# Four-bank transposes for the GLA half of the layer-0 out-projection, and new positions for the DVE panel work in the last FFN group and the PLE gate loop

A Trainium2 kernel in raw Bass, reviewed for correctness before it was run.

## The reference

~~~python
import jax, jax.numpy as jnp
from jax import lax
import numpy as np
D_MODEL = 2048
BATCH = 1
SEQ = 256
DEPTH = 2
PLE_DIM = 256
ROPE_THETA = 10000.0
NORM_EPS = 1e-6
Q_BLOCK = 128
NEG = -1e30
FORCE = 1e6
GLA_HEADS = 8
GLA_DK = 64
GLA_DV = 128
GLA_GATE_RANK = 16
GLA_TAU = 16.0
GLA_CHUNK = 64
MLA_HEADS = 8
MLA_Q_RANK = 512
MLA_KV_RANK = 512
MLA_NOPE = 128
MLA_ROPE = 64
MLA_V = 128
NSA_HEADS = 16
NSA_KV_GROUPS = 4
NSA_HPG = NSA_HEADS // NSA_KV_GROUPS
NSA_HEAD_DIM = 128
NSA_CMP_LEN = 32
NSA_CMP_STRIDE = 16
NSA_SEL_LEN = 64
NSA_SEL_TOPK = 16
NSA_WINDOW = 512
NSA_SEL_QCHUNK = 32
FFN_HIDDEN = -(-8 * D_MODEL // (3 * 256)) * 256
AB_SPLITS = (GLA_HEADS * GLA_DK, GLA_HEADS * GLA_DK, GLA_HEADS * GLA_DV, GLA_HEADS * GLA_DV,
             GLA_GATE_RANK, MLA_Q_RANK, MLA_KV_RANK, MLA_ROPE)
AB_IN = sum(AB_SPLITS)
AB_MIX = GLA_HEADS * GLA_DV + MLA_HEADS * MLA_V
NSA_KV_W = NSA_KV_GROUPS * NSA_HEAD_DIM
NSA_SPLITS = (NSA_HEADS * NSA_HEAD_DIM,) + (NSA_KV_W,) * 6 + (3 * NSA_HEADS,)
NSA_IN = sum(NSA_SPLITS)
NSA_MIX = NSA_HEADS * NSA_HEAD_DIM
kernel_name = "hybrid_gla_mla_nsa_sandwich_ple"
def split_cols(z, widths):
    out, off = [], 0
    for w in widths:
        out.append(z[..., off:off + w])
        off += w
    return out
def rms_norm(x, w):
    xf = x.astype(jnp.float32)
    y = xf * lax.rsqrt(jnp.mean(xf * xf, axis=-1, keepdims=True) + NORM_EPS)
    return (y * w.astype(jnp.float32)).astype(x.dtype)
def rope_tables(positions, dim):
    inv = jnp.power(ROPE_THETA, -jnp.arange(0, dim, 2, dtype=jnp.float32) / dim)
    ang = positions.astype(jnp.float32)[..., None] * inv
    return jnp.cos(ang), jnp.sin(ang)
def apply_rope(x, cos, sin):
    half = x.shape[-1] // 2
    xf = x.astype(jnp.float32)
    x1, x2 = xf[..., :half], xf[..., half:]
    return jnp.concatenate([x1 * cos - x2 * sin, x2 * cos + x1 * sin], axis=-1).astype(x.dtype)
def gla_chunked(q, k, v, log_a):
    B, H, S, dk = q.shape
    dv = v.shape[-1]
    L = GLA_CHUNK
    N = S // L
    f32 = jnp.float32
    qf = q.astype(f32).reshape(B, H, N, L, dk) * (dk ** -0.5)
    kf = k.astype(f32).reshape(B, H, N, L, dk)
    vf = v.astype(f32).reshape(B, H, N, L, dv)
    b = jnp.cumsum(log_a.astype(f32).reshape(B, H, N, L, dk), axis=3)
    b_end = b[:, :, :, -1:, :]
    q_dec = qf * jnp.exp(b)
    k_inv = kf * jnp.exp(-b)
    k_end = kf * jnp.exp(b_end - b)
    causal = jnp.tril(jnp.ones((L, L), dtype=bool))
    attn = jnp.where(causal, jnp.einsum('bhnid,bhnjd->bhnij', q_dec, k_inv), 0.0)
    o_intra = jnp.einsum('bhnij,bhnjv->bhniv', attn, vf)
    upd = jnp.einsum('bhnjd,bhnjv->bhndv', k_end, vf)
    decay = jnp.exp(b_end[:, :, :, 0, :])
    def step(state, inp):
        dec, u = inp
        return dec[..., None] * state + u, state
    s0 = jnp.zeros((B, H, dk, dv), f32)
    _, s_prev = lax.scan(step, s0, (jnp.moveaxis(decay, 2, 0), jnp.moveaxis(upd, 2, 0)))
    s_prev = jnp.moveaxis(s_prev, 0, 2)
    o_inter = jnp.einsum('bhnid,bhndv->bhniv', q_dec, s_prev)
    return (o_intra + o_inter).reshape(B, H, S, dv).astype(v.dtype)
def causal_attention_blocks(q, k, v, scale):
    B, H, S, dq = q.shape
    nb = S // Q_BLOCK
    q_b = jnp.moveaxis(q.reshape(B, H, nb, Q_BLOCK, dq), 2, 0)
    kpos = jnp.arange(S)
    def one(args):
        qb, i = args
        s = jnp.einsum('bhqd,bhkd->bhqk', qb, k).astype(jnp.float32) * scale
        qpos = i * Q_BLOCK + jnp.arange(Q_BLOCK)
        s = jnp.where(kpos[None, :] <= qpos[:, None], s, NEG)
        p = jax.nn.softmax(s, axis=-1)
        return jnp.einsum('bhqk,bhkd->bhqd', p.astype(v.dtype), v)
    o = lax.map(one, (q_b, jnp.arange(nb)))
    return jnp.moveaxis(o, 0, 2).reshape(B, H, S, v.shape[-1])
def gla_mla_mixer(h, cos64, sin64, w_in, w_alpha_up, b_alpha, gla_norm_w,
                  q_norm_w, w_uq, kv_norm_w, w_ukv, w_out):
    B, S, _ = h.shape
    z = h @ w_in
    q_g, k_g, v_g, g_g, a_lr, c_q, c_kv, k_r = split_cols(z, AB_SPLITS)
    def heads(t, n):
        return t.reshape(B, S, n, -1).transpose(0, 2, 1, 3)
    log_a = jax.nn.log_sigmoid((a_lr @ w_alpha_up + b_alpha).astype(jnp.float32)) / GLA_TAU
    o_gla = gla_chunked(heads(q_g, GLA_HEADS), heads(k_g, GLA_HEADS), heads(v_g, GLA_HEADS),
                        heads(log_a, GLA_HEADS))
    o_gla = rms_norm(o_gla.transpose(0, 2, 1, 3), gla_norm_w).reshape(B, S, -1) * jax.nn.silu(g_g)
    q = (rms_norm(c_q, q_norm_w) @ w_uq).reshape(B, S, MLA_HEADS, MLA_NOPE + MLA_ROPE).transpose(0, 2, 1, 3)
    kv = (rms_norm(c_kv, kv_norm_w) @ w_ukv).reshape(B, S, MLA_HEADS, MLA_NOPE + MLA_V).transpose(0, 2, 1, 3)
    q_rope = apply_rope(q[..., MLA_NOPE:], cos64[:, None], sin64[:, None])
    k_rope = apply_rope(k_r, cos64, sin64)[:, None]
    qm = jnp.concatenate([q[..., :MLA_NOPE], q_rope], axis=-1)
    km = jnp.concatenate([kv[..., :MLA_NOPE],
                          jnp.broadcast_to(k_rope, (B, MLA_HEADS, S, MLA_ROPE))], axis=-1)
    o_mla = causal_attention_blocks(qm, km, kv[..., MLA_NOPE:], (MLA_NOPE + MLA_ROPE) ** -0.5)
    o_mla = o_mla.transpose(0, 2, 1, 3).reshape(B, S, -1)
    return jnp.concatenate([o_gla, o_mla.astype(o_gla.dtype)], axis=-1) @ w_out
def nsa_compress(t, pos, w1, w2):
    S = t.shape[2]
    nc = (S - NSA_CMP_LEN) // NSA_CMP_STRIDE + 1
    idx = jnp.arange(nc)[:, None] * NSA_CMP_STRIDE + jnp.arange(NSA_CMP_LEN)[None, :]
    blocks = t[:, :, idx, :] + pos
    flat = blocks.reshape(blocks.shape[0], blocks.shape[1], nc, NSA_CMP_LEN * t.shape[-1])
    return jax.nn.gelu(flat @ w1) @ w2
def nsa_compressed_branch(q, kc, vc, cmp_pos, cmp_w1, cmp_w2, scale):
    S = q.shape[3]
    k_cmp = nsa_compress(kc, cmp_pos[0], cmp_w1[0], cmp_w2[0])
    v_cmp = nsa_compress(vc, cmp_pos[1], cmp_w1[1], cmp_w2[1])
    nc = k_cmp.shape[2]
    s = jnp.einsum('bgjsd,bgnd->bgjsn', q, k_cmp).astype(jnp.float32) * scale
    blk_end = jnp.arange(nc) * NSA_CMP_STRIDE + NSA_CMP_LEN - 1
    ok = blk_end[None, :] <= jnp.arange(S)[:, None]
    p = jnp.where(ok, jax.nn.softmax(jnp.where(ok, s, NEG), axis=-1), 0.0)
    o = jnp.einsum('bgjsn,bgnd->bgjsd', p.astype(v_cmp.dtype), v_cmp)
    return o, p
def nsa_select_blocks(p_cmp, S):
    nc = p_cmp.shape[-1]
    ns = S // NSA_SEL_LEN
    c_start = np.arange(nc) * NSA_CMP_STRIDE
    c_end = c_start + NSA_CMP_LEN
    s_start = np.arange(ns) * NSA_SEL_LEN
    s_end = s_start + NSA_SEL_LEN
    overlap = jnp.asarray(((c_start[:, None] < s_end[None, :]) &
                           (c_end[:, None] > s_start[None, :])).astype(np.float32))
    imp = jnp.einsum('bgjsn,nm->bgsm', p_cmp, overlap)
    t = jnp.arange(S)[:, None]
    m = jnp.arange(ns)[None, :]
    causal = m * NSA_SEL_LEN <= t
    cur = t // NSA_SEL_LEN
    forced = (m == 0) | (m == cur) | (m == cur - 1)
    score = jnp.where(causal, jnp.where(forced, FORCE, imp), -FORCE)
    val, idx = lax.top_k(score, min(NSA_SEL_TOPK, ns))
    return idx, val > -0.5 * FORCE
def nsa_selected_branch(q, ks, vs, sel_idx, sel_ok, scale):
    B, G, HG, S, dh = q.shape
    ns = S // NSA_SEL_LEN
    kk = sel_idx.shape[-1]
    Qc = NSA_SEL_QCHUNK
    nq = S // Qc
    k_blocks = ks.reshape(B, G, ns, NSA_SEL_LEN, dh)
    v_blocks = vs.reshape(B, G, ns, NSA_SEL_LEN, dh)
    q_ch = jnp.moveaxis(q.reshape(B, G, HG, nq, Qc, dh), 3, 0)
    i_ch = jnp.moveaxis(sel_idx.reshape(B, G, nq, Qc, kk), 2, 0)
    ok_ch = jnp.moveaxis(sel_ok.reshape(B, G, nq, Qc, kk), 2, 0)
    b_ix = jnp.arange(B)[:, None, None, None]
    g_ix = jnp.arange(G)[None, :, None, None]
    n_keys = kk * NSA_SEL_LEN
    def one(args):
        qc, ic, okc, c = args
        kg = k_blocks[b_ix, g_ix, ic].reshape(B, G, Qc, n_keys, dh)
        vg = v_blocks[b_ix, g_ix, ic].reshape(B, G, Qc, n_keys, dh)
        kpos = ic[..., None] * NSA_SEL_LEN + jnp.arange(NSA_SEL_LEN)
        qpos = c * Qc + jnp.arange(Qc)
        mask = (okc[..., None] & (kpos <= qpos[None, None, :, None, None])).reshape(B, G, Qc, n_keys)
        s = jnp.einsum('bgjqd,bgqkd->bgjqk', qc, kg).astype(jnp.float32) * scale
        p = jax.nn.softmax(jnp.where(mask[:, :, None], s, NEG), axis=-1)
        return jnp.einsum('bgjqk,bgqkd->bgjqd', p.astype(vg.dtype), vg)
    o = lax.map(one, (q_ch, i_ch, ok_ch, jnp.arange(nq)))
    return jnp.moveaxis(o, 0, 3).reshape(B, G, HG, S, dh)
def nsa_window_branch(q, kw, vw, scale):
    B, G, HG, S, dh = q.shape
    nb = S // Q_BLOCK
    span = NSA_WINDOW + Q_BLOCK
    pad = ((0, 0), (0, 0), (NSA_WINDOW, 0), (0, 0))
    k_pad = jnp.pad(kw, pad)
    v_pad = jnp.pad(vw, pad)
    q_b = jnp.moveaxis(q.reshape(B, G, HG, nb, Q_BLOCK, dh), 3, 0)
    def one(args):
        qb, i = args
        start = i * Q_BLOCK
        kb = lax.dynamic_slice_in_dim(k_pad, start, span, axis=2)
        vb = lax.dynamic_slice_in_dim(v_pad, start, span, axis=2)
        kpos = start - NSA_WINDOW + jnp.arange(span)
        qpos = start + jnp.arange(Q_BLOCK)
        mask = ((kpos[None, :] <= qpos[:, None]) & (kpos[None, :] > qpos[:, None] - NSA_WINDOW)
                & (kpos[None, :] >= 0))
        s = jnp.einsum('bgjqd,bgkd->bgjqk', qb, kb).astype(jnp.float32) * scale
        p = jax.nn.softmax(jnp.where(mask, s, NEG), axis=-1)
        return jnp.einsum('bgjqk,bgkd->bgjqd', p.astype(vb.dtype), vb)
    o = lax.map(one, (q_b, jnp.arange(nb)))
    return jnp.moveaxis(o, 0, 3).reshape(B, G, HG, S, dh)
def nsa_mixer(h, cos, sin, w_in, b_gate, cmp_pos, cmp_w1, cmp_w2, w_out):
    B, S, _ = h.shape
    G, HG, dh = NSA_KV_GROUPS, NSA_HPG, NSA_HEAD_DIM
    q, kc, vc, ks, vs, kw, vw, gl = split_cols(h @ w_in, NSA_SPLITS)
    q = apply_rope(q.reshape(B, S, G, HG, dh).transpose(0, 2, 3, 1, 4), cos[:, None, None], sin[:, None, None])
    def kvh(t):
        return t.reshape(B, S, G, dh).transpose(0, 2, 1, 3)
    kc = apply_rope(kvh(kc), cos[:, None], sin[:, None])
    ks = apply_rope(kvh(ks), cos[:, None], sin[:, None])
    kw = apply_rope(kvh(kw), cos[:, None], sin[:, None])
    vc, vs, vw = kvh(vc), kvh(vs), kvh(vw)
    scale = dh ** -0.5
    o_cmp, p_cmp = nsa_compressed_branch(q, kc, vc, cmp_pos, cmp_w1, cmp_w2, scale)
    sel_idx, sel_ok = nsa_select_blocks(p_cmp, S)
    o_sel = nsa_selected_branch(q, ks, vs, sel_idx, sel_ok, scale)
    o_win = nsa_window_branch(q, kw, vw, scale)
    gates = jax.nn.sigmoid((gl + b_gate).astype(jnp.float32)).reshape(B, S, G, HG, 3).transpose(0, 2, 3, 1, 4)
    o = gates[..., 0:1] * o_cmp + gates[..., 1:2] * o_sel + gates[..., 2:3] * o_win
    o = o.transpose(0, 3, 1, 2, 4).reshape(B, S, NSA_MIX).astype(h.dtype)
    return o @ w_out
def swiglu(h, w_gate, w_up, w_down):
    return (jax.nn.silu(h @ w_gate) * (h @ w_up)) @ w_down
def setup_inputs(seed: int = 0) -> dict:
    key = jax.random.key(seed)
    ks = jax.random.split(key, 32)
    f32 = jnp.float32
    NE = (DEPTH + 1) // 2
    NO = DEPTH // 2
    def nrm(k, shape, s):
        return jax.random.normal(k, shape, f32) * s
    def gain(k, shape):
        return 1.0 + 0.05 * jax.random.normal(k, shape, f32)
    return {
        "x": nrm(ks[0], (BATCH, SEQ, D_MODEL), 1.0),
        "p": nrm(ks[1], (DEPTH, BATCH, SEQ, PLE_DIM), 1.0),
        "positions": (jnp.arange(SEQ, dtype=jnp.int32)[None, :]
                      + jax.random.randint(ks[2], (BATCH, 1), 0, 1024, dtype=jnp.int32)),
        "ln_mix_pre": gain(ks[3], (DEPTH, D_MODEL)),
        "ln_mix_post": gain(ks[4], (DEPTH, D_MODEL)),
        "ln_ffn_pre": gain(ks[5], (DEPTH, D_MODEL)),
        "ln_ffn_post": gain(ks[6], (DEPTH, D_MODEL)),
        "ab_w_in": nrm(ks[7], (NE, D_MODEL, AB_IN), D_MODEL ** -0.5),
        "gla_w_alpha_up": nrm(ks[8], (NE, GLA_GATE_RANK, GLA_HEADS * GLA_DK), GLA_GATE_RANK ** -0.5),
        "gla_b_alpha": nrm(ks[9], (NE, GLA_HEADS * GLA_DK), 0.1),
        "gla_norm_w": gain(ks[10], (NE, GLA_DV)),
        "mla_q_norm_w": gain(ks[11], (NE, MLA_Q_RANK)),
        "mla_w_uq": nrm(ks[12], (NE, MLA_Q_RANK, MLA_HEADS * (MLA_NOPE + MLA_ROPE)), MLA_Q_RANK ** -0.5),
        "mla_kv_norm_w": gain(ks[13], (NE, MLA_KV_RANK)),
        "mla_w_ukv": nrm(ks[14], (NE, MLA_KV_RANK, MLA_HEADS * (MLA_NOPE + MLA_V)), MLA_KV_RANK ** -0.5),
        "ab_w_out": nrm(ks[15], (NE, AB_MIX, D_MODEL), AB_MIX ** -0.5),
        "nsa_w_in": nrm(ks[16], (NO, D_MODEL, NSA_IN), D_MODEL ** -0.5),
        "nsa_b_gate": nrm(ks[17], (NO, 3 * NSA_HEADS), 0.1),
        "nsa_cmp_pos": nrm(ks[18], (NO, 2, NSA_CMP_LEN, NSA_HEAD_DIM), 0.1),
        "nsa_cmp_w1": nrm(ks[19], (NO, 2, NSA_CMP_LEN * NSA_HEAD_DIM, NSA_HEAD_DIM),
                          (NSA_CMP_LEN * NSA_HEAD_DIM) ** -0.5),
        "nsa_cmp_w2": nrm(ks[20], (NO, 2, NSA_HEAD_DIM, NSA_HEAD_DIM), NSA_HEAD_DIM ** -0.5),
        "nsa_w_out": nrm(ks[21], (NO, NSA_MIX, D_MODEL), NSA_MIX ** -0.5),
        "ffn_w_gate": nrm(ks[22], (DEPTH, D_MODEL, FFN_HIDDEN), D_MODEL ** -0.5),
        "ffn_w_up": nrm(ks[23], (DEPTH, D_MODEL, FFN_HIDDEN), D_MODEL ** -0.5),
        "ffn_w_down": nrm(ks[24], (DEPTH, FFN_HIDDEN, D_MODEL), FFN_HIDDEN ** -0.5),
        "ple_w_gate": nrm(ks[25], (DEPTH, D_MODEL, D_MODEL), D_MODEL ** -0.5),
        "ple_b_gate": nrm(ks[26], (DEPTH, D_MODEL), 0.01),
        "ple_w_proj": nrm(ks[27], (DEPTH, PLE_DIM, D_MODEL), PLE_DIM ** -0.5),
    }
def reference(x, p, positions, ln_mix_pre, ln_mix_post, ln_ffn_pre, ln_ffn_post,
              ab_w_in, gla_w_alpha_up, gla_b_alpha, gla_norm_w, mla_q_norm_w, mla_w_uq,
              mla_kv_norm_w, mla_w_ukv, ab_w_out,
              nsa_w_in, nsa_b_gate, nsa_cmp_pos, nsa_cmp_w1, nsa_cmp_w2, nsa_w_out,
              ffn_w_gate, ffn_w_up, ffn_w_down, ple_w_gate, ple_b_gate, ple_w_proj):
    cos64, sin64 = rope_tables(positions, MLA_ROPE)
    cos128, sin128 = rope_tables(positions, NSA_HEAD_DIM)
    h = x
    for i in range(DEPTH):
        hn = rms_norm(h, ln_mix_pre[i])
        if i % 2 == 0:
            j = i // 2
            m = gla_mla_mixer(hn, cos64, sin64, ab_w_in[j], gla_w_alpha_up[j], gla_b_alpha[j],
                              gla_norm_w[j], mla_q_norm_w[j], mla_w_uq[j], mla_kv_norm_w[j],
                              mla_w_ukv[j], ab_w_out[j])
        else:
            j = i // 2
            m = nsa_mixer(hn, cos128, sin128, nsa_w_in[j], nsa_b_gate[j], nsa_cmp_pos[j],
                          nsa_cmp_w1[j], nsa_cmp_w2[j], nsa_w_out[j])
        h = h + rms_norm(m, ln_mix_post[i])
        f = swiglu(rms_norm(h, ln_ffn_pre[i]), ffn_w_gate[i], ffn_w_up[i], ffn_w_down[i])
        h = h + rms_norm(f, ln_ffn_post[i])
        gate = jax.nn.sigmoid(h @ ple_w_gate[i] + ple_b_gate[i])
        h = h + gate * (p[i] @ ple_w_proj[i])
    return h
_drawn_inputs = setup_inputs
def setup_inputs(seed=0):
    import zlib
    import numpy as np
    out = dict(_drawn_inputs(seed))
    spreads = {}
    factors = {'mla_q_norm_w': 4.369,
     'mla_kv_norm_w': 2.797,
     'nsa_b_gate': 3.275,
     'ple_b_gate': 44.771,
     'gla_w_alpha_up': 2.961,
     'gla_b_alpha': 6.716,
     'gla_norm_w': 4.79}
    for name, (base, spread) in spreads.items():
        noise = np.random.default_rng([zlib.crc32(name.encode()), seed]).standard_normal(out[name].shape)
        drawn = base * np.exp(spread * noise) if base else spread * noise
        out[name] = __import__('jax').numpy.asarray(drawn.astype(out[name].dtype))
    for name, factor in factors.items():
        out[name] = (out[name] * factor).astype(out[name].dtype)
    return out
~~~

## The kernel before

This version passed the check below.

Parts that the change does not touch are left out, as marked.

~~~python
from contextlib import ExitStack
import numpy as np
import concourse.bass as bass
from concourse import mybir
from concourse.alu_op_type import AluOpType as ALU
F32 = mybir.dt.float32
F32R = mybir.dt.float32r
U32 = mybir.dt.uint32
I32 = mybir.dt.int32
ACT = mybir.ActivationFunctionType
AX = mybir.AxisListType
P = 128
D = 2048
SEQ = 256
NT = SEQ // P
KC = D // P
FFN = 5632
PLE = 256
EPS = 1e-6
NEG = -1e30
TAU = 16.0
CMP_LEN, CMP_STRIDE, NCMP = 32, 16, 15
MLA_SCALE = float((128 + 64) ** -0.5)
NSA_SCALE = float(128 ** -0.5)
GELU_C = float(2.0 * np.sqrt(2.0 / np.pi))
TWO_PI = 6.283185307179586
# ... lines 27 to 29 left out
MAGIC = 12582912.0
PI_IN = 3.1415925
ZC0, ZC1, ZC2, QG, UQN, UQR, UKK, UKV, KG, VG, GG, OUT0 = 0, 1, 2, 3, 4, 6, 7, 9, 11, 12, 14, 16
FFN0 = OUT0 + 8
GROUPS = (4, 4, 3)
FFN_SLOTS = sum(2 * n + 4 for n in GROUPS)
# ... lines 36 to 38 left out
OUTS, FFNS = (OUT0, OUT1), (FFN0, FFN1)
PROJ = tuple(s + 4 for s in OUTS)
GATE = tuple(f + FFN_SLOTS for f in FFNS)
NSLOTS = GATE[1] + 4
W_GT = 48
W_ZC = 1104 // 3
W_VG = (512 + W_GT) // 2
TQ = {}
# ... lines 47 to 51 left out
TQ_END = _n
POW = ["mix0", "cqkv", "gla", "post0", "ffn0", "fpost0", "mix1", "post1", "ffn1", "fpost1"]
POW_W = {"mix0": 2, "cqkv": 4, "gla": 16}
def ffn_base(layer, g):
    return FFNS[layer] + sum(2 * n + 4 for n in GROUPS[:g])
MLA_STEPS = 4
NSA_STEPS = 16
MLA_AT = {(UKV + 2, 1): 0, (UKV + 2, 3): 1, (UKV + 3, 1): 2, (UKV + 3, 3): 3, (UKV + 4, 1): 4, (UKV + 4, 3): 5}
# ... lines 60 to 75 left out
NSA_AT = nsa_plan()
PP_AT = {(OUT0, 2): 0, (OUT1 + 1, 2): 1}
OUT_UNITS = ((0, 0), (0, 1), (1, 0), (1, 1), (0, 2), (1, 2), (0, 3), (1, 3))
CP_STEP = {0: 0, 4: 1, 8: 2, 12: 3}
GLA_AT = {(GG, 1): 0, (GG, 2): 1, (GG, 3): 2, (GG + 1, 0): 3, (GG + 1, 1): 4, (GG + 1, 2): 5}
KT_AT = {(SKC + 1, 1): 0, (SVC + 1, 1): 1, (SKS + 1, 1): 2, (SKW + 1, 1): 3}
def units(s):
    return 1 if UQN <= s < KG or any(p <= s < p + 4 for p in PROJ) else 4
BASE = [0]
# ... lines 85 to 94 left out
STAGED_ACT = staged((QG, GG, GG + 1, OUT0))
STAGED_DVE = staged((QG, GG, GG + 1, OUT0) + tuple(range(SQ + 1, OUT1 + 2)))
# ... lines 97 to 126 left out
def build(nc, T):
# ... lines 128 to 139 left out
    with ctx:
# ... lines 141 to 146 left out
        def sem(name):
            return ctx.enter_context(nc.semaphore(name))
# ... lines 149 to 152 left out
        BL = nc.alloc_sbuf_tensor_at("BL", [P, 2, CMP_LEN, 2, 60], F32R, offset=xb0)
# ... lines 154 to 174 left out
        GE = sb("GE", [P, 2, 4, 32])
# ... lines 176 to 180 left out
        ZS = 58112
# ... lines 182 to 198 left out
        AT = [zt("ATa", 24576, [P, 2, 512]), zt("ATb", 32768, [P, 2, 512])]
# ... lines 200 to 205 left out
        BT = zt("BT", 40960, [P, CMP_LEN, 60])
        VB = zt("VB", 24576, [P, 4, 4, P])
        QT = zt("QT", 48640, [P, 2, 4, SEQ])
        GX, GU = zt("GX", 48640, [P, 2, 60]), zt("GU", 49152, [P, 2, 60])
# ... lines 210 to 213 left out
        XA, XB, PX = (XAh, XAl), (XBh, XBl), (PXh, PXl)
        PG = ctx.enter_context(nc.psum_tensor("PG", [P, 2, NT, 512], F32))
        MB = ctx.enter_context(nc.psum_tensor("MB", [P, 4, 512], F32))
# ... lines 217 to 254 left out
        N_START, N_CONST = 10, 6
# ... lines 256 to 263 left out
        def _(sp):
# ... lines 265 to 285 left out
            U = Ring()
# ... lines 287 to 307 left out
            for layer in range(2):
# ... lines 309 to 321 left out
                for g, n in enumerate(GROUPS):
                    b, p0 = ffn_base(layer, g), sum(GROUPS[:g])
                    with sp.Fori(0, n) as i:
                        k_units(i * 2 + b, wg[layer], i * 512 + 512 * p0)
                        k_units(i * 2 + (b + 1), wu[layer], i * 512 + 512 * p0)
                    with sp.Fori(0, 4) as i:
                        k_units(i + (b + 2 * n), wd[layer], i * 512, kc=n, c0=4 * p0, wrap=FFN)
                with sp.Fori(0, 4) as i:
                    k_units(i + GATE[layer], plg[layer], i * 512)
# ... lines 331 to 370 left out
            step(pool.memset(AL[:, :], 1.0))
            step(pool.memset(GE[:, :, :, :], 0.0))
            step(pool.memset(Pc[:, :, :, :], 0.0))
            pool.memset(sm[:, :], 0.0).then_inc(const_mk, 1)
            for k, name in enumerate(POW):
                w = POW_W.get(name, 2)
                pool.wait_ge(pw_req, k + 1)
                pool.tensor_tensor(pwo[:, 0:w], pwi[:, 0:w], mhalf[:, 0:w], ALU.pow).then_inc(pw_done, 1)
                if name == "cqkv":
                    pool.wait_ge(gu_ps, 1)
                    pool.wait_ge(ge_v, 1)
                    pool.memset(AT[0][:, :, :], 0.0)
                    pool.memset(AT[1][:, :, :], 0.0).then_inc(at_zero, 1)
                if name == "mix1":
                    pool.wait_ge(bt_ok, 2)
                    pool.memset(VB[:, :, :, :], 0.0).then_inc(vb_zero, 1)
        @block.tensor
        def _(pe):
            mm = nc.tensor.matmul
            pstep = Steps(pe, pe_step)
            U = Ring()
            def transpose_in(src, n, q, b0=0):
                for b in range(b0, b0 + n):
                    if not (isinstance(q, int) and q + b < 2):
                        pe.wait_ge(tx_lo, q + (b - 1))
                    k = b % 2
                    for c in range(2):
                        for m in range(NT):
                            o = c * SEQ + m * P
                            t = nc.tensor.transpose(MB[:, k, o:o + P], src(2 * b + c, m), ident[:, :])
                    t.then_inc(tx_ps, 1)
            def unit(s, j, X, kc=4, ncol=512, need=None, par=None, pos=None, banks=None):
                pe.wait_ge(hi_ready, U(s) + (j + 1))
                pe.wait_ge(lo_ready, U(s) + (j + 1))
                if need is not None:
                    pe.wait_ge(tx_lo, need)
                par = s % 2 if par is None else par
                pos = j if pos is None else pos
                bank = (lambda m: PG[:, par, m, 0:ncol]) if banks is None else banks
                k = U.place(s, j) % 2
                for c in range(kc):
                    chunk = max(pos, 0) * kc + c
                    hh, ll = (w[:, k, c * ncol:(c + 1) * ncol] for w in (wh, wl))
                    for m in range(NT):
                        o = bank(m)
                        xh, xl = (x[:, chunk, m * P:(m + 1) * P] for x in X)
                        beg = c == 0 and pos in (0, -1)
                        end = c == kc - 1 and pos in (3, -1)
                        mm(o, xh, hh, start=beg, stop=False)
                        mm(o, xh, ll, start=False, stop=False)
                        last = mm(o, xl, hh, start=False, stop=end)
                last.then_inc(unit_done, 1)
            def unit_t(s, X, x0):
# ... lines 424 to 426 left out
                for c in range(4):
                    for f in range(4):
                        o = PG[:, s % 2, f // 2, (f % 2) * SEQ:(f % 2 + 1) * SEQ]
                        hh, ll = (w[:, k, c * 512 + f * P:c * 512 + (f + 1) * P] for w in (wh, wl))
                        xh, xl = (x[:, x0 + c, :] for x in X)
                        mm(o, hh, xh, start=(c == 0 and f % 2 == 0), stop=False, skip_group_check=True)
                        mm(o, hh, xl, start=False, stop=False, skip_group_check=True)
                        last = mm(o, ll, xh, start=False, stop=(c == 3), skip_group_check=True)
                last.then_inc(unit_done, 1)
            def banks_free(s):
                if isinstance(s, int) and s < 2:
                    return
                pe.wait_ge(evac_a, s - 1)
                pe.wait_ge(evac_v, s - 1)
            def mla_step(t):
# ... lines 442 to 445 left out
                if 2 <= t:
                    for b in range(2):
                        hd = 2 * (t - 2) + b
                        for m in range(NT):
                            for kt in range(m + 1):
                                p0 = (m + kt) * P
                                last = mm(MB[:, 2 * b + m, 384:512], Vm[:, kt, hd * P:(hd + 1) * P],
                                          PT0[:, b, p0:p0 + P], start=(kt == 0), stop=(kt == m))
                    last.then_inc(pv_done, 1)
                if 1 <= t <= MLA_STEPS:
# ... lines 456 to 470 left out
            def nsa_step(t):
                if t == 0:
                    pe.wait_ge(kt_sb, 4)
                if 2 <= t:
# ... lines 475 to 477 left out
                    for m in range(NT):
                        o = MB[:, 2, m * P:(m + 1) * P]
                        mm(o, VB[:, g, j, :], PcT[:, g % 2, m * P:(m + 1) * P], start=True, stop=False)
                        for b, v in enumerate((vs, vw)):
                            for kt in range(m + 1):
                                p0 = (m + kt) * P
                                last = mm(o, v[:, kt, g * P:(g + 1) * P], PT1[:, b, p0:p0 + P],
                                          start=False, stop=(b == 1 and kt == m))
# ... lines 486 to 504 left out
                if 1 <= t <= NSA_STEPS:
# ... lines 506 to 513 left out
                    last.then_inc(pt_done, 1)
            def four_heads(banks, src, n0=0):
                for c in range(4):
                    for m in range(NT):
# ... lines 518 to 522 left out
            def gla_gap(k):
# ... lines 524 to 534 left out
                if k == 2:
                    pe.wait_ge(ge_v, 1)
                    four_heads(lambda b: MB[:, b, :], lambda c, m: qg[:, m, c * P:(c + 1) * P])
                    four_heads(lambda b: MB[:, 2 + b, :], lambda c, m: kinv[:, m, c * P:(c + 1) * P]).then_inc(gt_ps, 1)
                if k == 3:
                    pe.wait_ge(gt_sb, 1)
# ... lines 541 to 585 left out
            def nsa_op(op, g):
                ob = (SQ + 2 + g) % 2
                if op == "qt":
                    pe.wait_ge(qe_ok, g + 1)
                    four_heads(lambda b: PG[:, ob, b, :],
                               lambda c, m: zq[:, g % 2, m, c * P:(c + 1) * P]).then_inc(qt_ps, 1)
                if op == "cs":
                    pe.wait_ge(qt_sb, g + 1)
# ... lines 594 to 602 left out
            def gap(s, j):
                if (s, j) == (QG, 2):
                    pe.wait_ge(zn_ok, 1)
                    transpose_in(lambda c, m: zc[:, m, 16 + c * P:16 + (c + 1) * P], 4, TQ["cqkv"])
                    for m in range(NT):
                        last = nc.tensor.transpose(MB[0:16, 2, m * P:(m + 1) * P], zc[:, m, 0:16], ident[:, :])
                    last.then_inc(al_ps, 1)
                if (s, j) == (UQR + 2, 0):
                    pe.wait_ge(qr_ok, 1)
                    pe.wait_ge(kr_ok, 1)
                    pe.wait_ge(al_sb, 1)
                    pe.wait_ge(tx_lo, TQ["gla"])
                    four_heads(lambda b: MB[:, 2 + b, :], lambda c, m: qr[:, m, c * P:(c + 1) * P])
                    for m in range(NT):
                        last = nc.tensor.transpose(MB[:, 1, m * P:(m + 1) * P],
                                                   krd[:, m, :, :].rearrange("p a e -> p (a e)"), ident[:, :])
                    last.then_inc(qrt_ps, 1)
                if (s, j) in MLA_AT:
                    t = MLA_AT[(s, j)]
                    if t == 0:
                        pe.wait_ge(qrt_sb, 1)
                        pe.wait_ge(evac_a, UKK + 2)
                        pe.wait_ge(evac_v, UKK + 2)
                    if t == 2:
                        pe.wait_ge(evac_a, UKV + 2)
                        pe.wait_ge(evac_v, UKV + 2)
                    mla_step(t)
                if (s, j) in GLA_AT:
                    if GLA_AT[(s, j)] == 0:
                        pe.wait_ge(att_v, MLA_STEPS + 2)
                    gla_gap(GLA_AT[(s, j)])
                if (s, j) == (OUT0, 1):
                    pe.wait_ge(go_ok, 1)
                    transpose_in(lambda c, m: gg[:, m, c * P:(c + 1) * P], 4, TQ["gla"])
                if (s, j) in PP_AT:
                    layer = PP_AT[(s, j)]
                    pe.wait_ge(pp_in, 16 * layer + 16)
                    transpose_in(lambda c, m: pp[:, m, c * P:(c + 1) * P], 1, TQ[f"p{layer}"])
                if (s, j) in KT_AT:
                    k = KT_AT[(s, j)]
                    pe.wait_ge(ke_ok, k + 1)
                    if k == 1:
                        pe.wait_ge(evac_a, SVC + 1)
                    if k:
                        pe.wait_ge(kt_sb, k)
                    four_heads(lambda b: MB[:, 2 + b, :], lambda c, m: KB[:, k % 2, m, c * P:(c + 1) * P])\
                        .then_inc(kt_ps, 1)
                if (s, j) == (SW1 + 1, 2):
                    pe.wait_ge(gl_ok, 1)
                    pe.wait_ge(tx_lo, TQ["p1"])
                    mm(MB[:, 0, 0:P], w2s[:, 0, :], GE[:, 0, :, :].rearrange("p g n -> p (g n)"), start=True, stop=True)
                    for g in range(4):
                        for jj in range(4):
                            last = mm(MB[32 * jj:32 * jj + 32, 1, g * P:(g + 1) * P], GE[:, 1, g, :], w2s[:, 1, :],
                                      start=True, stop=True)
# ... lines 658 to 669 left out
            def fresh_slot(s, src, q, ready, count):
# ... lines 671 to 675 left out
                if q:
                    pe.wait_ge(tx_lo, q)
                for m in range(NT):
                    pe.wait_ge(ready[m], count[m])
# ... lines 680 to 684 left out
                for j in range(4):
                    unit(s, j, XA, *shape_of(s), need=q + 2 * j + 2)
                    if j < 2:
                        for b in (4 + 2 * j, 5 + 2 * j):
                            pe.wait_ge(tx_lo, q + b - 3)
                            transposed(b, 0)
                            transposed(b, 1).then_inc(tx_ps, 1)
            def norm_slot(k, s, name):
                fresh_slot(s, Fm, TQ[name], (hn_a, hn_v), (k + 1, k + 1))
            pe.wait_ge(vt_sb, 2)
            norm_slot(0, 0, "mix0")
            for s in range(1, OUT0):
                banks_free(s)
                for j in range(units(s)):
                    if s in (UQN, UQN + 1):
                        unit_t(s, XB, 0)
                    elif s == UQR:
                        unit(s, j, XB, pos=-1)
                    elif s in (UKK, UKK + 1):
                        unit_t(s, XB, 4)
                    elif s in (UKV, UKV + 1):
                        unit(s, j, (XBh[:, 4:8, :], XBl[:, 4:8, :]), pos=-1)
                    else:
                        unit(s, j, XA, *shape_of(s), pos=-1 if units(s) == 1 else None)
                    if (s, j) == (QG, 3):
                        pe.wait_ge(tx_lo, TQ["gla"])
                    gap(s, j)
            for layer in range(2):
                s0 = OUTS[layer]
                if layer == 0:
                    banks_free(s0)
                    for j in range(4):
                        if j == 0:
                            pe.wait_ge(att_v, MLA_STEPS + 2)
                        if j == 2:
                            pe.wait_ge(tx_lo, TQ["p0"])
                        unit(s0, j, XB)
                        gap(s0, j)
                else:
                    for n, (panel, part) in enumerate(OUT_UNITS):
                        if part == 0:
                            nsa_guard(OUT1 + panel)
                            banks_free(OUT1 + panel)
                        pe.wait_ge(head_ok, 4 * part + 4)
                        unit(OUT1 + n // 4, n % 4, XB, par=(OUT1 + panel) % 2, pos=part)
                        gap(OUT1 + n // 4, n % 4)
                U.loop(s0)
                with pe.Fori(0, 3 - layer) as i:
                    banks_free(i + (s0 + 1 + layer))
                    for j in range(4):
                        unit(i + (s0 + 1 + layer), j, XB, par=(i + (s0 + 1 + layer)) % 2)
                for i in range(4):
                    if i >= 2:
                        banks_free(PROJ[layer] + i - 2)
                    unit(PROJ[layer] + i, 0, PX, kc=2, need=TQ[f"ffn{layer}"], par=(PROJ[layer] + i) % 2, pos=-1,
                         banks=(lambda m: MB[:, 2 * i + m, :]) if i < 2 else None)
                U.loop(FFNS[layer])
                pe.wait_ge(evac_a, PROJ[layer] + 2)
                norm_slot((1, 3)[layer], FFNS[layer], f"ffn{layer}")
                for g, n in enumerate(GROUPS):
                    b = ffn_base(layer, g)
                    q0 = TQ[f"hid{layer}"] + 2 * sum(GROUPS[:g])
                    def hid_in(p):
                        pe.wait_ge(evac_v, p * 2 + (b + 2))
                        transpose_in(lambda c, m: Hb[:, m, c * P:(c + 1) * P], 2, q=p * 2 + q0)
                    for j in range(0 if g else 4, 8):
                        if j % 4 == 0:
                            banks_free(b + j // 4)
                        unit(b + j // 4, j % 4, XA)
                    with pe.Fori(0, n - 1) as i:
                        for j in range(8):
# ... lines 756 to 759 left out
                            if j == 1:
                                hid_in(i)
                    d0 = b + 2 * n
                    banks_free(d0)
                    for j in range(4):
                        need = q0 + 2 * n if (j + 1) * n > 4 * (n - 1) else q0 + 2 * (n - 1)
                        unit(d0, j, XB, kc=n, need=need)
                        if j == 1:
                            hid_in(n - 1)
                    with pe.Fori(0, 3) as i:
                        banks_free(i + (d0 + 1))
                        for j in range(4):
                            unit(i + (d0 + 1), j, XB, kc=n, par=(i + (d0 + 1)) % 2)
                fresh_slot(GATE[layer], h, TQ[f"ple{layer}"], (upd, upd), (4 * layer + 3, 4 * layer + 4))
                with pe.Fori(0, 3) as i:
                    banks_free(i + (GATE[layer] + 1))
# ... lines 776 to 780 left out
                for s in range(L1 + 1, OUT1):
                    banks_free(s)
                    nsa_guard(s)
                    for j in range(units(s)):
                        if s == SW1:
# ... lines 786 to 789 left out
                            for l in range(16):
                                o = PG[:, s % 2, kv, 0:120]
                                hh, ll = (w[:, buf, l * P:(l + 1) * P] for w in (wh, wl))
                                b = BL[:, kv, 16 * k + l, :, :]
                                mm(o, hh, b.rearrange("p a n -> p (a n)"), start=(k == 0 and l == 0), stop=False,
                                   skip_group_check=True)
                                last = mm(o[:, 0:60], ll, b[:, 0, :], start=False, stop=(k == 1 and l == 15),
                                          skip_group_check=True)
                            last.then_inc(unit_done, 1)
# ... lines 799 to 802 left out
        def _(act):
            A = nc.scalar.activation
            step = Steps(act, act_step)
            U = Ring()
            def flat(t):
                return t.rearrange("p a t -> p (a t)")
            def split(s, j, w=None):
# ... lines 810 to 814 left out
                A(wh[:, place % 2, 0:w], raw[:, place, 0:w], ACT.Copy).then_inc(hi_ready, 1)
            def split_in(X, n, q, c0, col=None, b0=0, banks=2):
                for b in range(b0, b0 + n):
                    act.wait_ge(tx_ps, q + (b + 1))
# ... lines 819 to 821 left out
                    else:
# ... lines 823 to 826 left out
                        last.then_inc(tx_hi, 1)
            def fresh_slot(s, name, col=None, done=0, after=lambda: None):
                for j in range(4):
                    if j == 2:
# ... lines 831 to 834 left out
                    if j <= 1 and j >= done:
                        split(s, j)
            def norm_sums(k, mid=lambda: None):
                if k == 0:
                    act.wait_ge(x_in, 32)
# ... lines 840 to 857 left out
            def mla_stage(t):
# ... lines 859 to 863 left out
                if t >= 2:
                    act.wait_ge(pv_done, t - 1)
                    for b in range(2):
                        last = A(XBh[:, 2 * (t - 2) + b, :].rearrange("p (m t) -> p m t", m=2),
                                 MB[:, 2 * b:2 * b + 2, 384:512], ACT.Copy)
                    last.then_inc(o_hi, 1)
            def nsa_stage(t):
                if t >= 2:
                    act.wait_ge(pv_done, MLA_STEPS + t - 1)
                    A(XBh[:, t - 2, :], MB[:, 2, 0:SEQ], ACT.Copy).then_inc(o_hi, 1)
                if t in CP_STEP:
                    g = CP_STEP[t]
# ... lines 876 to 930 left out
                    act.wait_ge(evac_v, SGT + 1)
                    A(gates[:, :, :], gates[:, :, :], ACT.Tanh, scale=0.5).then_inc(gx_e, 1)
                    act.drain().then_inc(evac_a, 1)
                else:
                    act.drain().then_inc(evac_a, 1)
            def at_gap(k):
                if k == (QG, 2):
                    act.wait_ge(tx_ps, TQ["cqkv"] + 1)
                    split_in(XBh, 4, TQ["cqkv"], 0, 64)
                    act.wait_ge(al_ps, 1)
                    act.wait_ge(const_mk, 1)
                    A(AL[0:16, :], MB[0:16, 2, 0:SEQ], ACT.Copy).then_inc(al_sb, 1)
                if k == (UQR + 2, 0):
                    act.wait_ge(qrt_ps, 1)
                    A(flat(QrT[:, :, :]), flat(MB[:, 2:4, :]), ACT.Copy)
                    A(KrT[:, :], MB[:, 1, 0:SEQ], ACT.Copy).then_inc(qrt_sb, 1)
                if k in MLA_AT:
                    mla_stage(MLA_AT[k])
                if k in GLA_AT:
                    gla_stage(GLA_AT[k])
                if k == (OUT0, 1):
                    split_in(XBh, 4, TQ["gla"], 8)
                    act.wait_ge(go_ok, 1)
                    act.dma_start(wbc[:, :], T["ln_mix_post"][0:1, :].broadcast_to([P, D])).then_inc(wbc_in, 16)
                    act.dma_start(pp[:, :, :], p_d[0]).then_inc(pp_in, 16)
                if k in PP_AT:
                    split_in(PXh, 1, TQ[f"p{PP_AT[k]}"], 0)
                if k in KT_AT:
                    n = KT_AT[k]
                    act.wait_ge(kt_ps, n + 1)
                    A(flat((kcT, vcT, ksT, kwT)[n][:, :, :]), flat(MB[:, 2:4, :]), ACT.Copy).then_inc(kt_sb, 1)
                if k == (SW1 + 1, 2):
                    act.wait_ge(c2_ps, 1)
                    A(flat(KcT[:, :, :]), MB[:, 0, 0:P], ACT.Copy).then_inc(c2_a, 1)
                for op, g in NSA_AT.get(k, ()):
                    if op == "qt":
                        act.wait_ge(qt_ps, g + 1)
                        A(flat(QT[:, g % 2, :, :]), flat(PG[:, (SQ + g) % 2, :, :]), ACT.Copy).then_inc(qt_sb, 1)
                    if op == "cs":
                        act.wait_ge(cs_in, g + 1)
                        A(csc[:, :, :, :], csc[:, :, :, :], ACT.Exp).then_inc(cs_e, 1)
                    if op == "st":
                        nsa_stage(g)
# ... lines 974 to 1002 left out
            for layer in range(2):
# ... lines 1004 to 1048 left out
                for g, n in enumerate(GROUPS):
                    b = ffn_base(layer, g)
                    q0 = TQ[f"hid{layer}"] + 2 * sum(GROUPS[:g])
                    def gate_tanh(s):
                        act.wait_ge(unit_done, U.end(s))
                        act.wait_ge(evac_v, s)
                        A(Eb[:, :, :], PG[:, b % 2, :, :], ACT.Tanh, scale=0.5).then_inc(evac_a, 1)
                    def down_panel(i, g, d):
                        s = i + d
                        if g == 0:
# ... lines 1059 to 1149 left out
        def _(v):
            V = nc.vector
            step = Steps(v, dve_step)
            U = Ring()
            def flat(t):
                return t.rearrange("p a t -> p (a t)")
            def split(s, j, w=None):
# ... lines 1157 to 1160 left out
                V.tensor_tensor(wl[:, k, 0:w], raw[:, place, 0:w], wh[:, k, 0:w].bitcast(F32),
                                ALU.subtract).then_inc(lo_ready, 1)
            def split_in(X, n, q, c0, col=None, b0=0, banks=2):
                for b in range(b0, b0 + n):
                    v.wait_ge(tx_hi, q + (b + 1))
                    src = MB[:, b % banks, :]
                    if col is None:
                        c = bass.ds(c0 + 2 * b, 2)
                        V.tensor_tensor(flat(X[1][:, c, :]), src, flat(X[0][:, c, :]).bitcast(F32),
                                        ALU.subtract).then_inc(tx_lo, 1)
                    else:
                        for c in range(2):
                            k = 2 * b + c
                            last = V.scalar_tensor_tensor(
                                X[1][:, c0 + k, :], src[:, c * SEQ:(c + 1) * SEQ], vcol[:, col + k:col + k + 1],
                                X[0][:, c0 + k, :].bitcast(F32), ALU.mult, ALU.subtract)
                        last.then_inc(tx_lo, 1)
            def ask(name):
                v.wait_ge(pw_done, POW.index(name) + 1)
            def fresh_slot(s, name, col=None, done=0):
                for j in range(4):
# ... lines 1182 to 1184 left out
                    if j <= 1 and j >= done:
                        split(s, j)
            def norm_out(k, between=lambda: None):
                name = ("mix0", "ffn0", "mix1", "ffn1")[k]
                v.wait_ge(ssq, 2 * k + 2)
# ... lines 1190 to 1196 left out
                V.tensor_scalar(Fm[:, 1, :], h[:, 1, :], pwo[:, 1:2], None, ALU.mult).then_inc(hn_v, 1)
            def post_norm(name, between=lambda: None, mid=lambda: None):
                step(V.tensor_reduce(pwi[:, 0:2], ss[:, :, :], AX.X, ALU.add))
                V.tensor_scalar(pwi[:, 0:2], pwi[:, 0:2], 1.0 / D, EPS, ALU.mult, ALU.add).then_inc(pw_req, 1)
# ... lines 1201 to 1225 left out
            cur = [0]
            def softmax(t, SP, scale, gate=None, meanwhile=lambda: None):
                v.wait_ge(s_done, t + 1)
                for b in range(2):
# ... lines 1230 to 1412 left out
            def compressed(g):
# ... lines 1414 to 1420 left out
                c8 = csc[:, :, :, :].rearrange("p m j n -> p (m j) n")
                col = lambda k: cst[:, k, :].rearrange("p (a n) -> p a n", n=1).broadcast_to([P, 8, 16])
                step(V.tensor_reduce(cst[:, 0, :], c8, AX.X, ALU.max))
                V.tensor_tensor(c8, c8, col(0), ALU.subtract).then_inc(cs_in, 1)
# ... lines 1425 to 1442 left out
                step(V.tensor_scalar(kk[:, :, :], kk[:, :, :], MAGIC, None, ALU.subtract))
                for c in (C1, C2, C3):
                    step(V.scalar_tensor_tensor(flat(ang[:, :, :]), flat(kk[:, :, :]), -c, flat(ang[:, :, :]),
                                                ALU.mult, ALU.add))
                step(V.tensor_scalar(ang[:, :, :], ang[:, :, :], PI_IN, -PI_IN, ALU.min, ALU.max))
                step(V.scalar_tensor_tensor(flat(kk[:, :, :]), flat(ang[:, :, :]), -1.0, flat(ang[:, :, :]),
                                            ALU.mult, ALU.min))
                V.tensor_scalar(kk[:, :, :], kk[:, :, :], TWO_PI / 4, None, ALU.add).then_inc(ang_ok, 1)
            early = set()
            def split_once(s, j):
                if (s, j) not in early:
                    split(s, j)
                    early.add((s, j))
            def at_gap(k):
                if k == (QG, 2):
                    split_in(XB, 4, TQ["cqkv"], 0, 64)
                if k in MLA_AT:
                    mla_stage(MLA_AT[k])
                if k in GLA_AT:
                    gla_stage(GLA_AT[k])
                if k == (OUT0, 1):
                    split_in(XB, 4, TQ["gla"], 8)
                if k in PP_AT:
                    split_in(PX, 1, TQ[f"p{PP_AT[k]}"], 0)
                if k == (SW1 + 1, 2):
                    v.wait_ge(vb_zero, 1)
                    v.wait_ge(c2_ps, 1)
                    for jj in range(4):
                        r = slice(32 * jj, 32 * jj + 32)
                        last = V.tensor_copy(VB[r, :, jj, :], MB[r, 1, :].rearrange("p (g t) -> p g t", g=4))
                    last.then_inc(c2_v, 1)
                for op, g in NSA_AT.get(k, ()):
                    if op == "cs":
                        compressed(g)
                    if op == "st":
                        x = 4 * k[0] + k[1] + 2
                        nsa_stage(g, lambda: split_once(x // 4, x % 4))
            def stage(s, j):
                if j == evac_stage(s):
                    evac(s - 1)
                if (s, j) == (ZC1, 0):
                    angles()
                if (s, j) == (ZC2, 2):
# ... lines 1486 to 1524 left out
            for layer in range(2):
# ... lines 1526 to 1554 left out
                v.sem_inc(evac_v, 4)
                post_norm(f"post{layer}", mid=lambda: split(pr + 1, 0, 1024))
                split(pr + 2, 0, 1024)
                norm_out((1, 3)[layer], lambda: split(pr + 3, 0, 1024))
                U.loop(f0)
                split(f0, 0)
                fresh_slot(f0, f"ffn{layer}", 16 + 32 * layer, done=1)
                for g, n in enumerate(GROUPS):
                    b = ffn_base(layer, g)
                    q0 = TQ[f"hid{layer}"] + 2 * sum(GROUPS[:g])
                    def silu(s):
                        v.wait_ge(evac_a, s + 1)
                        V.scalar_tensor_tensor(Eb[:, :, :], Eb[:, :, :], 1.0, PG[:, b % 2, :, :],
                                               ALU.add, ALU.mult).then_inc(evac_v, 1)
                    def hidden(s):
                        v.wait_ge(unit_done, U.end(s))
                        v.wait_ge(evac_v, s)
                        V.scalar_tensor_tensor(Hb[:, :, :], Eb[:, :, :], 0.5, PG[:, (b + 1) % 2, :, :],
                                               ALU.mult, ALU.mult).then_inc(evac_v, 1)
                    def down_panel(i, g, d):
                        s = i + d
                        v.wait_ge(unit_done, U.end(s))
# ... lines 1577 to 1583 left out
                        V.tensor_tensor(Fm[:, 1, c], PG[:, s % 2, 1, :], Fm[:, 1, c], ALU.add).then_inc(evac_v, 1)
                    def weigh(i):
                        c = bass.ds(i * 512, 512)
                        v.wait_ge(wbc_in, 16 * (3 * layer + 2))
# ... lines 1588 to 1591 left out
                    if g:
                        split(b, 0)
                        split(b, 1)
                        down_panel(3, g - 1, d0)
                        split(b, 2)
                        split(b, 3)
# ... lines 1598 to 1602 left out
                    with v.Fori(0, n - 1) as i:
                        s = i * 2 + (b + 2)
                        split(s, 0)
                        split(s, 1)
                        hidden(i * 2 + (b + 1))
                        split(s, 2)
                        split_in(XB, 2, i * 2 + q0, i * 4)
                        split(s, 3)
                        split(s + 1, 0)
                        split(s + 1, 1)
                        silu(s)
                        split(s + 1, 2)
                        split(s + 1, 3)
                    d0 = b + 2 * n
                    w = n * 512
                    split(d0, 0, w)
                    split(d0, 1, w)
                    hidden(d0 - 1)
                    split(d0, 2, w)
                    split_in(XB, 2, q0 + 2 * (n - 1), 4 * (n - 1))
                    split(d0, 3, w)
                    with v.Fori(0, 3) as i:
                        step.enter(i, 1 if g == 2 else 0)
                        for j in range(4):
                            split(i + (d0 + 1), j, w)
                            if j == 1:
                                down_panel(i, g, d0)
                            if j == 2 and g == 2:
                                weigh(i)
                        step.leave(3)
                gt0 = GATE[layer]
                def gate_add(i):
                    s = i + gt0
                    v.wait_ge(unit_done, U.end(s))
                    v.wait_ge(wbc_in, 16 * (3 * layer + 3))
                    c = bass.ds(i * 512, 512)
                    V.tensor_tensor(Eb[:, 0, :], PG[:, s % 2, 0, :], wbc[:, c], ALU.add)
                    V.tensor_tensor(Eb[:, 1, :], PG[:, s % 2, 1, :], wbc[:, c], ALU.add).then_inc(evac_v, 1)
                def gate_mul(i):
                    s, c = i + gt0, bass.ds(i * 512, 512)
                    v.wait_ge(evac_a, s + 1)
                    step(V.scalar_tensor_tensor(Eb[:, :, :], Eb[:, :, :], 1.0, PJ[:, :, c], ALU.add, ALU.mult))
                    V.scalar_tensor_tensor(h[:, :, c], Eb[:, :, :], 0.5, h[:, :, c],
                                           ALU.mult, ALU.add).then_inc(h_ok, 1)
                split(gt0, 0)
                down_panel(3, 2, d0)
                v.wait_ge(evac_v, d0 + 4)
                v.wait_ge(sq_done, 12 * layer + 12)
                post_norm(f"fpost{layer}", lambda: weigh(3))
                fresh_slot(gt0, f"ple{layer}", done=1)
                with v.Fori(0, 3) as i:
                    step.enter(i, 1)
                    for j in range(4):
                        split(i + (gt0 + 1), j)
                        if j == 1:
                            gate_add(i)
                        if j == 2:
                            gate_mul(i)
                    step.leave(3)
                if layer == 1:
                    gate_add(3)
                    gate_mul(3)
                    break
                split(L1, 0)
                gate_add(3)
                gate_mul(3)
                norm_out(2)
                fresh_slot(L1, "mix1", 32, done=1)
                for s in range(L1 + 1, OUT1 + 2):
                    for j in range(units(s)):
                        split_once(s, j)
                        stage(s, j)
                stage(OUT1 + 1, 4)
def kernel(**inputs):
    import concourse.bacc as bacc
    from concourse.bass_utils import run_bass_kernel_spmd
    nc = bacc.Bacc("TRN2", target_bir_lowering=False, num_devices=1, dynamic_dma_scratch_size=1024)
    arrays, tensors = {}, {}
    for name, value in inputs.items():
# ... lines 1682 to 1688 left out
        tensors[name] = nc.dram_tensor(f"in_{name}", a.shape, mybir.dt.from_np(a.dtype), kind="ExternalInput").ap()
    inv = np.power(10000.0, -np.arange(0, 128, 2) / 128.0).astype(np.float32)[None, :]
    arrays["in_rope_inv"] = inv
    tensors["rope_inv"] = nc.dram_tensor("in_rope_inv", inv.shape, F32, kind="ExternalInput").ap()
    tensors["out"] = nc.dram_tensor("out", (1, SEQ, D), F32, kind="ExternalOutput").ap()
# ... lines 1694 to 1697 left out
~~~

## The change

The GLA output is transposed through all four MB banks, so TensorE can issue the four blocks without waiting for earlier blocks to be split. The out-projection then waits only for the two blocks that each unit reads. On VectorE, the evacuation of a finished slot in the last down-projection group and in the PLE gate loop moves ahead of the second weight split. The weighing and gate multiply follow right after that split, so the tail work starts sooner.

~~~diff
--- before.py
+++ after.py
@@ -388,13 +388,12 @@
         def _(pe):
             mm = nc.tensor.matmul
             pstep = Steps(pe, pe_step)
             U = Ring()
-            def transpose_in(src, n, q, b0=0):
-                for b in range(b0, b0 + n):
-                    if not (isinstance(q, int) and q + b < 2):
-                        pe.wait_ge(tx_lo, q + (b - 1))
-                    k = b % 2
+            def transpose_in(src, n, q, banks=2):
+                for b in range(n):
+                    pe.wait_ge(tx_lo, q + (b - 1 if banks == 2 else 0))
+                    k = b % banks
                     for c in range(2):
                         for m in range(NT):
                             o = c * SEQ + m * P
                             t = nc.tensor.transpose(MB[:, k, o:o + P], src(2 * b + c, m), ident[:, :])
@@ -632,9 +631,9 @@
                         pe.wait_ge(att_v, MLA_STEPS + 2)
                     gla_gap(GLA_AT[(s, j)])
                 if (s, j) == (OUT0, 1):
                     pe.wait_ge(go_ok, 1)
-                    transpose_in(lambda c, m: gg[:, m, c * P:(c + 1) * P], 4, TQ["gla"])
+                    transpose_in(lambda c, m: gg[:, m, c * P:(c + 1) * P], 4, TQ["gla"], 4)
                 if (s, j) in PP_AT:
                     layer = PP_AT[(s, j)]
                     pe.wait_ge(pp_in, 16 * layer + 16)
                     transpose_in(lambda c, m: pp[:, m, c * P:(c + 1) * P], 1, TQ[f"p{layer}"])
@@ -715,10 +714,10 @@
                     banks_free(s0)
                     for j in range(4):
                         if j == 0:
                             pe.wait_ge(att_v, MLA_STEPS + 2)
-                        if j == 2:
-                            pe.wait_ge(tx_lo, TQ["p0"])
+                        if j >= 2:
+                            pe.wait_ge(tx_lo, TQ["gla"] + 2 * j - 2)
                         unit(s0, j, XB)
                         gap(s0, j)
                 else:
                     for n, (panel, part) in enumerate(OUT_UNITS):
@@ -948,9 +947,9 @@
                     mla_stage(MLA_AT[k])
                 if k in GLA_AT:
                     gla_stage(GLA_AT[k])
                 if k == (OUT0, 1):
-                    split_in(XBh, 4, TQ["gla"], 8)
+                    split_in(XBh, 4, TQ["gla"], 8, banks=4)
                     act.wait_ge(go_ok, 1)
                     act.dma_start(wbc[:, :], T["ln_mix_post"][0:1, :].broadcast_to([P, D])).then_inc(wbc_in, 16)
                     act.dma_start(pp[:, :, :], p_d[0]).then_inc(pp_in, 16)
                 if k in PP_AT:
@@ -1460,9 +1459,9 @@
                     mla_stage(MLA_AT[k])
                 if k in GLA_AT:
                     gla_stage(GLA_AT[k])
                 if k == (OUT0, 1):
-                    split_in(XB, 4, TQ["gla"], 8)
+                    split_in(XB, 4, TQ["gla"], 8, banks=4)
                 if k in PP_AT:
                     split_in(PX, 1, TQ[f"p{PP_AT[k]}"], 0)
                 if k == (SW1 + 1, 2):
                     v.wait_ge(vb_zero, 1)
@@ -1623,13 +1622,15 @@
                     split(d0, 3, w)
                     with v.Fori(0, 3) as i:
                         step.enter(i, 1 if g == 2 else 0)
                         for j in range(4):
+                            if j == 1 and g == 2:
+                                down_panel(i, g, d0)
                             split(i + (d0 + 1), j, w)
-                            if j == 1:
+                            if j == 1 and g == 2:
+                                weigh(i)
+                            if j == 1 and g < 2:
                                 down_panel(i, g, d0)
-                            if j == 2 and g == 2:
-                                weigh(i)
                         step.leave(3)
                 gt0 = GATE[layer]
                 def gate_add(i):
                     s = i + gt0
@@ -1652,12 +1653,12 @@
                 fresh_slot(gt0, f"ple{layer}", done=1)
                 with v.Fori(0, 3) as i:
                     step.enter(i, 1)
                     for j in range(4):
+                        if j == 1:
+                            gate_add(i)
                         split(i + (gt0 + 1), j)
                         if j == 1:
-                            gate_add(i)
-                        if j == 2:
                             gate_mul(i)
                     step.leave(3)
                 if layer == 1:
                     gate_add(3)
~~~

## The check

The check is the build for the chip, then a run in the instruction-level simulator with its race detector on. The run must end, and the outputs must be finite and agree with the reference within bounds. The ways it can end:

A. it passes
B. a data race: two accesses to the same memory (SBUF, PSUM or DRAM) that nothing orders, a PSUM bank conflict among them
C. a semaphore race: a wait that different increments can meet, or an increment or clear that is not ordered with a wait and can change what the wait sees
D. deadlock or hang: instructions wait on each other for ever, whether the build finds the cycle, the simulator stops, or the run times out
E. NaN or inf turns up in an output or on the way
F. wrong values: finite, but they differ from the reference by more than the check allows
G. a read of memory that was never written or still holds another tile's data, or an access out of bounds
H. the build refuses the kernel: no space, an operand or instruction that the hardware rules do not allow, or a check of the builder such as low-precision accumulation
I. the chip stops the program with an error

## The review, before the run

**MB banks 2 and 3 at `(OUT0, 1)`.** This is the new reuse.
- The latest earlier users are the MLA steps and the GLA gaps. MLA is closed by `pe.wait_ge(att_v, MLA_STEPS + 2)`.
- The last GLA gap is `(GG + 1, 2)`, and no visible gap uses MB between it and `(OUT0, 1)`.
- `pe.wait_ge(go_ok, 1)` guards the finished `gg`. It is computed from the GLA output, so reads of that output in any bank should precede it.
- `wait_ge(tx_lo, q + 0)` also requires every `cqkv` block to be split. Four blocks in four distinct banks then need no further wait.

**Readers use the same bank.** DVE `split_in` has `src = MB[:, b % banks, :]` and now gets `banks=4`. ACT `split_in` already takes `banks`. Its body is hidden, but the existing `fresh_slot` wait `tx_lo >= q + b - 3` is a four-bank schedule, so the parameter appears to be in use.

**Out-projection waits.** Block b fills chunks 8+2b and 9+2b.
- Unit j=2 reads chunks 8..11, which are blocks 0 and 1. Its wait is `gla + 2`.
- Unit j=3 reads chunks 12..15, which are blocks 2 and 3. Its wait is `gla + 4`.
- `tx_lo` follows `tx_hi` on DVE, so both halves of X are covered.

**Next MB users.**
- The `p0` transpose writes bank 0 after `tx_lo >= TQ["p0"] - 1 = gla + 3`, and block 0 needs only `gla + 1`.
- The PROJ units write all four banks after `need=TQ["ffn0"]`, which covers `p0` and all GLA blocks.
- The pp and wbc DMAs still follow the fourth ACT block, hence the last read of `gg`.

**Removed guard in `transpose_in`.** The old skip applied only to q + b < 2. `mix0` takes eight blocks through `fresh_slot`, so `cqkv` starts at 8. The two-bank formula is otherwise the same, and no visible caller passes `b0`.

**Down panels, g == 2.** `down_panel(i)` waits `U.end(d0 + i)`.
- All four splits of that slot were issued in the previous trip, or before the loop for i=0.
- PE needs only `evac >= s - 1`, which earlier panels supply.
- Split (s+1, 1) reuses the buffer of unit (s, 3), so it already waited for the same event. No new cycle arises.
- PE may write PG of the other parity meanwhile, which is a different bank.

**`weigh(i)` after split 1.** It overwrites Fm in place, and ACT takes the squares of Fm first.
- If it waits for `sq_done`, ACT must be able to reach square i. Even if ACT does that after its split (s+1, 3), it needs unit (s+1, 1), whose lo half DVE has now produced. There is no deadlock within the trip.
- If it instead leaned on the `hi_ready` of split 2 for order, the move would be a race. Its wait lines are hidden. The explicit `v.wait_ge(sq_done, 12 * layer + 12)` before `weigh(3)` shows the hazard is known. This place deserves the least trust.

**Gate loop.** `gate_add(i)` waits for the finished slot and `wbc_in`, and signals `evac_v`. ACT applies tanh to Eb. `gate_mul(i)` waits `evac_a >= s + 1`.
- In the old order `gate_add` followed split 1, so ACT's tanh comes after its own split 1. DVE's split 1 still precedes `gate_mul`.
- A tanh placed as late as ACT's split 3 would still be reachable.
- `gate_mul(0)` writes h after all units of slot gt0, so every transpose of h has been consumed.
- Eb is rewritten only after the previous multiply: `gate_add` waits for all units of its slot, and the last of these need DVE splits issued after that multiply.

**Counts.** Increments per trip of `evac_v`, `lo_ready`, `h_ok` and the single step per trip are unchanged. Only their order against the splits moves.

**Numerics.** The operands and the accumulation order are the same as before. No memory becomes readable before it is written.

Chances: A 86%, B 5%, C 1%, D 4%, E 0.5%, F 2%, G 0.5%, H 0.5%, I 0.5%.
Forecast: A.

## The result

The version passed the check.

## Which parts matter

Each of these was run through the same check:

- the change without its part at lines 392 to 396 (from `def transpose_in(src, n, q, b0=0):`) of the kernel before: was refused by the build ("IndexError: slice (Some(1024), Some(1152), None) for dimension 2 is out of range [0, 1024] for [128, 2, 1024] /   line 722, in _: gap(s0, j) /   line 636, in gap: transpose_in(lambda c, m: gg[:, m, c * P:(c + 1) * P], 4, TQ["gla"], 4)")
- the change without its part at lines 636 to 636 (from `transpose_in(lambda c, m: gg[:, m, c * P:(c + 1) * P], 4, TQ["gla"])`) of the kernel before: gave wrong values ("output 0 (1, 256, 2048): relative error 6.181e-01 (under 2e-2 is asked for); farthest at (0, 100, 303): -4.3245930671691895 for 3.052107334136963")
- the change without its part at lines 719 to 720 (from `if j == 2:`) of the kernel before: passed the check

## Why

**Four banks, one map on three engines.** The GLA transposes now write `MB[:, k, o:o + P]` with `k = b % banks`, and DVE reads `src = MB[:, b % banks, :]`. Both get 4, as does ACT's `split_in`. Two runs decide how tightly these parts belong together.
- With the call on PE left at two banks, PE puts blocks 2 and 3 into banks 0 and 1 while DVE reads banks 2 and 3. Every count is still met, so nothing hangs. The run ended with relative error 6.181e-01.
- With the old `transpose_in`, the fourth argument binds to `b0`. Then b starts at 4, `src(2 * b + c, m)` asks for chunk 8, and columns 1024 to 1152 of the 1024-wide `gg` stop the build with the IndexError.

**Reuse of the banks.** Four blocks in four banks need no wait on one another, only on earlier users. `pe.wait_ge(tx_lo, q + (b - 1 if banks == 2 else 0))` covers earlier split blocks. `pe.wait_ge(go_ok, 1)` covers the GLA results, if `go_ok` comes after their last read; its producer is among the lines left out. The parentheses matter. Without them the expression would parse as `(q + b - 1) if ... else 0`, and the four-bank call would wait for nothing (not run).

**Out-projection waits.** Block b fills chunks 8 + 2b and 9 + 2b. Unit 2 reads chunks 8 to 11, blocks 0 and 1, and waits for `gla + 2`. Unit 3 reads chunks 12 to 15, blocks 2 and 3, and waits for `gla + 4`. The run that kept the old single wait on `TQ["p0"]` passed, so the finer waits are not needed for correct values; the old wait serves too. That run does not show that a wait can be dropped. With `2 * j - 4`, the `tx_lo` wait before unit 2 would cover no GLA block (not run).

**Last down-projection group.** `down_panel(i, g, d0)` waits for `U.end(s)` with s = d0 + i. DVE issued all four splits of that slot earlier: before the loop for i = 0, in the previous trip otherwise. So the panel may stand before split 1 of the next slot. It reads `PG[:, s % 2, ...]` while PE fills the other parity. `weigh(i)` still follows `down_panel(i)` in program order, as it must to weigh the completed sum; what orders the two accesses beyond program order is among the lines left out. One `weigh` per trip matches `step.enter(i, 1 if g == 2 else 0)`.

**Gate loop.** `gate_add(i)` waits for a slot whose splits are all issued. `gate_mul(i)` waits for `evac_a >= s + 1`, which ACT signals in lines left out (by the arithmetic, after a tanh), and stands after split 1. Even if ACT's tanh stood after its last split of the next slot, units 0 and 1 of that slot would have both DVE halves and could finish. `gate_mul(i)` writes `h` after the `U.end(gt0 + i)` wait in `gate_add`, so the transposes of `h` feeding the gate units are already consumed.

**Not settled.** The two DVE loop moves and the `banks=4` on ACT and DVE have no run of their own; the two passing runs, the whole change and the one with the old `TQ["p0"]` wait, held all of them together. Apart from the `wbc_in` wait in `weigh`, the waits inside `weigh`, `split` and ACT's side of these loops are among the lines left out, so the pass shows that the order holds in the simulator but not which line holds it.

## On a chip

The pass covers the simulator's timing with its race detector; no chip run is shown. The Trainium skill's page "PSUM — Partial Sum Buffer" says the chip does not arbitrate two engines on one bank and quadrant but raises an error, so on a chip the four-bank reuse rests on the kernel's own waits, among them those on `att_v`, `tx_ps`, `tx_hi`, `tx_lo` and `go_ok`.

## The review in hindsight

The forecast of A was right. The deciding steps were checking that writer and reader use the same bank number, and counting chunks against the waits `gla + 2` and `gla + 4`. The run with PE left at two banks shows that the first of these was the right thing to check: there the counts hold and the values fail.

The loop analysis was also sound: it placed every split of the finished slot before the moved `down_panel`, and it tried a late ACT tanh before ruling out a cycle. It named `weigh(i)` as the least trusted place because its waits are left out. No separate run tests that place; its support is the two passing runs, which both held the move.

One real looseness: the review gave `TQ["p0"] - 1` as `gla + 3` and a start of 8 for `cqkv` as facts, though the table that sets them is among the lines left out. The eight blocks of `fresh_slot` and the four GLA blocks make these numbers likely, not certain.

## What to carry to other kernels

When a transfer between engines through PSUM goes from two banks to four, check the bank formula on the writer and on every reader: a mismatch can meet every semaphore count and still give wrong values, as the run with PE at two banks did. When a parameter of a helper is replaced, check every positional call, since a number can bind to the old meaning. When one wait is split into finer ones, list the blocks each consumer reads and compare that with its count.
